# A change to a kernel

A Trainium2 kernel in raw Bass. Each change is traced through the code before it is run; then its result is given, and at the end why.

## The inputs

From the reference program:

~~~python
D_MODEL = 1024
BATCH = 1
SEQ = 1024
DEPTH = 2
DEC_BATCH = 8
DEC_SEQ = 8
PAST_LEN = 1024
PAGE_SIZE = 128
N_A = (DEPTH + 1) // 2
N_C = DEPTH // 2
HD = 64
H_A = (D_MODEL // 2) // HD
KVH = 2
HPG = H_A // KVH
L_CMP = 32
L_SEL = 64
N_SEL = 8
WINDOW = 512
ROPE_THETA = 10000.0
Q_BLOCK = 128
FORCE_BONUS = 1.0e4
NEG_INF = -1.0e30
TINY = 1.0e-30
C_B = D_MODEL // 2
CONV_W = 31
D_C = D_MODEL
POOL_WINDOWS = (2, 4, 8, 16)
N_POOL_GROUPS = 4
G_C = D_C // N_POOL_GROUPS
POOL_HIST = max(POOL_WINDOWS) - 1
D_FF = int(math.ceil(8 * D_MODEL / 3 / 256)) * 256
ALPHA = (2 * DEPTH) ** 0.25
BETA = (8 * DEPTH) ** -0.25
Q_COLS = H_A * HD
KV_COLS = KVH * HD
GATE_COLS = 3 * H_A
IN_A = Q_COLS + 6 * KV_COLS + GATE_COLS + 2 * C_B
OUT_A = Q_COLS + C_B
kernel_name = 'nsa_conformer_pool_deepnorm_step'
~~~

The reference program's inputs, by name, type and shape:

~~~text
x_prompt: float32 [1, 1024, 1024]
x_sample: float32 [8, 8, 1024]
cache_kv: float32 [1, 80, 128, 4, 2, 64]
state_win: float32 [1, 8, 512, 2, 2, 64]
state_conv: float32 [1, 8, 30, 512]
state_pool: float32 [1, 8, 15, 1024]
page_table: int32 [8, 8]
w_in_a: float32 [1, 1024, 2328]
w_cmp_k: float32 [1, 32, 64, 64]
pe_cmp_k: float32 [1, 32, 64]
w_cmp_v: float32 [1, 32, 64, 64]
pe_cmp_v: float32 [1, 32, 64]
conv_w: float32 [1, 31, 512]
conv_b: float32 [1, 512]
conv_ln_g: float32 [1, 512]
conv_ln_b: float32 [1, 512]
w_out_a: float32 [1, 1024, 1024]
w_in_c: float32 [1, 1024, 1024]
w_grp_c: float32 [1, 4, 256, 256]
scale_c: float32 [1, 1024]
w_out_c: float32 [1, 1024, 1024]
ln1_g: float32 [2, 1024]
ln1_b: float32 [2, 1024]
ln2_g: float32 [2, 1024]
ln2_b: float32 [2, 1024]
w1: float32 [2, 1024, 2816]
w3: float32 [2, 1024, 2816]
w2: float32 [2, 2816, 1024]
~~~

## The kernel

This version passes the check below. Parts that the changes do not touch are left out, as marked.

~~~python
from contextlib import ExitStack
import concourse.bass as bass
from concourse import mybir
F32 = mybir.dt.float32
F32R = mybir.dt.float32r
I32 = mybir.dt.int32
ACT = mybir.ActivationFunctionType
ALU = mybir.AluOpType
AX = mybir.AxisListType
P = 128
D = 1024
KT = D // P
NP_TOK = 1024
SB, SS = 8, 8
T = NP_TOK + SB * SS
CH = 364
NCH = 3
TP = CH * NCH
LAST = NP_TOK - 2 * CH
# ... lines 20 to 27 left out
FG = FT // 2
NB = 32
PAGES = 8
JOB = 32
# ... lines 32 to 35 left out
EPS = 1e-5
SCALE = HD ** -0.5
ALPHA = 4 ** 0.25
TAKEN = -3.0e38
W_HIST = 512
PH = 15
PUP = PH + NP_TOK
PUS = PH + SS
PUW = PUP + SB * PUS
# ... lines 45 to 47 left out
N_IN = len(IN_ORDER)
N_FFN = 3 * FT
AT_IN, AT_OUT = 0, N_IN
AT_F0 = AT_OUT + KT
AT_INC = AT_F0 + N_FFN
AT_GRP = AT_INC + KT
AT_OUTC = AT_GRP + 2
# ... lines 55 to 63 left out
PR_SC = PR_CN + 4
PR_LN = PR_SC + 8
PR_N = PR_LN + 64
# ... lines 67 to 77 left out
def build(nc, xT, wst, params, consts, att_c, smp_c, cosT, sinT, pe_t, cw_k, cw_v, hist_c, hist_p, invc,
# ... lines 79 to 81 left out
    def place(name, shape, dt, at):
        return nc.alloc_sbuf_tensor_at(name, shape, dt, offset=at)
    def size(*dims):
        n = 4
        for d in dims:
            n *= d
        return -(-n // 32) * 32
    def region(n):
        at = base[0]
        base[0] += n
        return at
    r_x = region(2 * size(KT, TP))
    r_y = region(size(KT, TP))
# ... lines 95 to 101 stand in the diff
    Y = place("Y", [P, KT, TP], F32, r_y)
    XRAW = place("XRAW", [P, KT, TP], F32, r_y)
    RAW = place("RAW", [P, RING, 1024], F32, r_w)
    WH = place("WH", [P, RING, 1024], F32R, r_w + size(RING, 1024))
    WL = place("WL", [P, RING, 1024], F32R, r_w + 2 * size(RING, 1024))
    CST = place("CST", [P, 3, P], F32, r_c)
    PR = place("PR", [P, PR_N], F32, r_c + size(3 * P))
    ident, ones_d, ones_c = CST[:, 0, :], CST[:, 1, :], CST[:, 2, :]
# ... lines 110 to 165 left out
    ST = scratch("ST", [P, 288])
# ... lines 167 to 169 left out
    def ffn_t(name, shape, dt=F32):
        t = place(name, shape, dt, f[0])
        f[0] += size(*shape[1:])
        return t
# ... lines 174 to 190 stand in the diff
    with ctx:
        PS = ctx.enter_context(nc.psum_tensor("PS", [P, 8, 512], F32))
        def sem(name):
            return ctx.enter_context(nc.semaphore(name))
# ... lines 195 to 197 left out
        w_free = sem("w_free")
# ... lines 199 to 202 left out
        full = {s: sem(f"full_{s}") for s in ("in", "out", "f0", "inc", "grp", "outc", "f1")}
        free = {s: sem(f"free_{s}") for s in ("in", "out", "inc", "grp", "outc")}
        set_free = {s: [sem(f"set_free_{s}_{q}") for q in range(2)] for s in ("f0", "f1")}
# ... lines 206 to 213 left out
        dv = sem("dv")
# ... lines 215 to 234 left out
        s_pv, s_mixed, s_outT, s_ms = sem("s_pv"), sem("s_mixed"), sem("s_outT"), sem("s_ms")
        ms_hi = sem("ms_hi")
        ln_in, ln_mean, ln_cent, ln_sq = sem("ln_in"), sem("ln_mean"), sem("ln_cent"), sem("ln_sq")
# ... lines 238 to 243 stand in the diff
        q_hi, q_lo = sem("q_hi"), sem("q_lo")
        cv_hi, cv_lo = sem("cv_hi"), sem("cv_lo")
        p_t0, p_t1, p_c0, p_c1 = sem("p_t0"), sem("p_t1"), sem("p_c0"), sem("p_c1")
        p_pv, p_mixed = sem("p_pv"), sem("p_mixed")
        p_ot, p_ohi, p_olo = sem("p_ot"), sem("p_ohi"), sem("p_olo")
        silu_done = [sem("silu_done0"), sem("silu_done1")]
        ht_done = [sem("ht_done0"), sem("ht_done1")]
        hh_done = [sem("hh_done0"), sem("hh_done1")]
        hl_done = [sem("hl_done0"), sem("hl_done1")]
        y_full = [sem("y_full0"), sem("y_full1")]
        y_free = [sem("y_free0"), sem("y_free1")]
        x_again = sem("x_again")
        up_zero, up_in, d_done, dh_done, dl_done, zh_done, zl_done = (
            sem("up_zero"), sem("up_in"), sem("d_done"), sem("dh_done"), sem("dl_done"), sem("zh_done"), sem("zl_done"))
        hp_loaded = sem("hp_loaded")
        inv_loaded = sem("inv_loaded")
        stored = sem("stored")
# ... lines 261 to 281 left out
        GU = 1 + 2 * R
        SPLITS = [(QT[:, r, :], QH[:, r, :], QL[:, r, :]) for r in range(R)] + \
# ... lines 284 to 302 left out
        def page_loads(eng, job, part):
            n, b = JOB // 2, job % 2
            for i0 in range(0, n, BATCH):
                at = JOB * b + n * part + i0
# ... lines 307 to 322 left out
        def _(sp):
# ... lines 324 to 357 left out
            for bb in range(2):
                for g in range(G):
                    for r in range(R):
                        at = 32 * (2 * bb + g) + r * SS
# ... lines 362 to 366 left out
            def sample_pages(gi):
                b2 = gi % 2
                for i0 in range(0, 2 * PAGES, BATCH):
                    at = 2 * PAGES * gi + i0
# ... lines 371 to 401 left out
        def _(pe):
            pe.sem_inc(w_free, RING)
            used = [0]
            def passes(out, w, x, start, stop):
                mm = pe.matmul(out, w[0], x[0], start=start, stop=False)
                if used[0]:
                    mm.then_inc(w_free, used[0])
# ... lines 409 to 413 left out
            def tile(n, s, bank_set, st, col=0, ks=range(KT), release=True, x_wait=False):
                pe.wait_ge(w_split, n + (1 + RING))
                for c in range(NCH):
                    for q, k in enumerate(ks):
                        if x_wait and c == 0:
                            pe.wait_ge(x_split, k + 1)
                        mm = passes(PS[:, 3 * bank_set + c, 0:CH], weight(s, col + q * P),
                                    (XH[:, k, c * CH:(c + 1) * CH], XL[:, k, c * CH:(c + 1) * CH]),
                                    q == 0, q == len(ks) - 1)
                mm.then_inc(full[st], 1)
                if release:
                    used[0] += 1
# ... lines 426 to 443 stand in the diff
                    done = 2
                else:
                    pe.wait_ge(free[st], 1)
                    tile(n0, n0 % RING, 0, st, x_wait=(st == "in"))
                    done = 1
                loops = (count - done) // 6
                if loops > 1:
                    first_of = done
                    with pe.Fori(0, loops) as it:
                        for j in range(6):
                            one(it * 6 + (first_of + j), (n0 + first_of + j) % RING, first_of + j)
# ... lines 455 to 460 stand in the diff
                    mm = pe.matmul(PS[:, c, 0:CH], ones, src[:, k, c * CH:(c + 1) * CH], start=(k == 0), stop=(k == nk - 1))
                    if k == 0 and used[0]:
                        mm.then_inc(w_free, used[0])
                        used[0] = 0
                mm.then_inc(ln_mean, 1)
            def var(sq, ones, nk, b, c):
                pe.wait_ge(ln_sq, b + c + 1)
                for k in range(nk):
                    mm = pe.matmul(PS[:, 3 + c, 0:CH], ones, sq[:, k, :], start=(k == 0), stop=(k == nk - 1))
                mm.then_inc(ln_var, 1)
# ... lines 471 to 473 left out
                for c in range(NCH):
                    var(SQC, ones_c, CT, 0, c)
            def wide_mean(L, c):
# ... lines 477 to 490 stand in the diff
            project("in", AT_IN, N_IN)
            pe.wait_ge(c_loaded, 5 * 16)
# ... lines 493 to 496 left out
            pe.wait_ge(free["in"], 2 + N_IN)
# ... lines 498 to 532 left out
            for gi in range(4):
                b2 = gi % 2
                def pairs():
                    for bb in range(2):
                        for g in range(G):
                            j = 2 * bb + g
                            at = NP_TOK + (2 * gi + bb) * SS
# ... lines 540 to 605 left out
            def scores(n):
# ... lines 607 to 615 left out
                else:
                    q = [t[feat, r, i * P:(i + 1) * P] for t in (QH, QL)]
                    keys = [t[kind == "win"] for t in (KH, KL)]
                    for h in range(-(-nk // 4)):
                        w = min(4, nk - 4 * h) * P
                        at = (k0 + 4 * h) * P
# ... lines 622 to 685 left out
            values(len(units) - 1)
            turn_out(QT_N - 1, len(units))
# ... lines 688 to 694 stand in the diff
                    tile(n, s, bank_set, st)
                def second(n, s, it, last=False):
                    pe.wait_ge(w_split, n + (2 + RING))
                    for q in range(2):
                        pe.wait_ge(hl_done[q], it + layer * FG)
                    order = [(m, c) for c in range(NCH) for m in range(KT)] if last else \
                        [(m, c) for m in range(KT) for c in range(NCH)]
                    for e, (m, c) in enumerate(order):
                        if last and e == KT + 2:
# ... lines 704 to 710 stand in the diff
                                        (HH[:, q, c * CH:(c + 1) * CH], HL[:, q, c * CH:(c + 1) * CH]),
                                        q == 0, q == 1)
                        mm.then_inc(y_full[e % 2], 1)
                    used[0] += 2
                for q in range(2):
                    pe.wait_ge(set_free[st][q], 1)
                two_tiles(st, n0, 2 * layer + 1)
                for q in range(2, 4):
                    hidden(n0 + q, (n0 + q) % RING, q % 2, q // 2)
                with pe.Fori(1, FG) as it:
                    at = 6 * it - 2
                    for q in range(2):
                        hidden(at + (n0 + q), (n0 + 4 + q) % RING, q, it * 2)
                    second(at + (n0 + 2), (n0 + 6) % RING, it)
                    for q in range(2):
# ... lines 726 to 733 stand in the diff
                n, g = AT_GRP + e // 2, POOL_ORDER[2 * e] // 2
                pe.wait_ge(dl_done, 2 * e + 2)
                for m in range(2):
                    pe.wait_ge(free["grp"], 2 * e + m + 1)
# ... lines 738 to 746 stand in the diff
            for s in free.values():
                act.sem_inc(s, 2)
            for s in set_free.values():
                act.sem_inc(s[0], 1)
            def banks(s):
                return PS[:, 3 * s:3 * s + 3, 0:CH]
            def chunks(ap):
                return ap.rearrange("p (c t) -> p c t", c=NCH)
            for s in range(RING):
                act.dma_start(RAW[:, s, :], wst[s]).then_inc(raw_loaded[s], 16)
            for k in range(KT):
                act.wait_ge(x_loaded[k], 16)
                act.activation(XH[:, k, :], XRAW[:, k, :], ACT.Copy).then_inc(x_hi, 1)
            rots = sgs = 0
            act.wait_ge(hist_loaded, 16 * CT)
            for n, name in enumerate(IN_ORDER):
                src = banks(n % 2)
                act.wait_ge(full["in"], n + 1)
# ... lines 765 to 852 left out
            def split_high(n):
                src, hi, _ = SPLITS[n]
                act.activation(hi, src, ACT.Copy).then_inc(q_hi, 1)
            def conv_norm():
# ... lines 857 to 860 left out
                for c in range(NCH):
                    act.wait_ge(ln_cent, c + 1)
                    if c:
                        act.wait_ge(ln_var, c)
                    act.activation(SQC[:, :, :], CA[:, :, c * CH:(c + 1) * CH], ACT.Square).then_inc(ln_sq, 1)
                    split_high(R + c)
# ... lines 867 to 912 stand in the diff
            def exps(n):
                i, g, kind, r, k0, nk = units[n]
                act.wait_ge(p_masked, n + 1)
                at = 208 + 8 * (n // GU % 2) + 4 * (kind == "sel") + r
                act.activation(PB[:, n % 2, 0:nk * P], PB[:, n % 2, 0:nk * P], ACT.Exp, bias=ST[:, 224 + n % 2:225 + n % 2],
                               scale=-1.0, accum_out=ST[:, at:at + 1]).then_inc(p_exp, 1)
            def cmp_exps(n):
                act.wait_ge(p_cin, n // GU + 1)
                act.activation(ST[:, 0:P], ST[:, 0:P], ACT.Exp, scale=SCALE).then_inc(p_cexp, 1)
            def second_half(n):
                if units[n][5] > first[n]:
# ... lines 924 to 926 left out
                    act.activation(PTB[:, n % 2, first[n] * P:units[n][5] * P], PS[:, 5, 0:(units[n][5] - first[n]) * P],
                                   ACT.Copy).then_inc(p_c1, 1)
            def out_high(i):
                act.wait_ge(p_ot, i + 1)
                act.activation(XH[:, 0:4, i * P:(i + 1) * P], PS[:, 5, :].rearrange("p (r q) -> p r q", r=R), ACT.Copy).then_inc(p_ohi, 1)
# ... lines 932 to 941 left out
            for c in range(CT):
                act.activation(CA[:, c, :], CA[:, c, :], ACT.Silu).then_inc(cv_act, 1)
            act.wait_ge(cv_act, CT)
            act.wait_ge(p_pv, len(units))
# ... lines 946 to 990 stand in the diff
                act.wait_ge(full["inc"], KT)
                act.activation(XH[:, m, 0:NP_TOK], UP[:, m, PH:PUP], ACT.Copy).then_inc(dh_done, 1)
                act.activation(XH[:, m, NP_TOK:T].rearrange("p (b s) -> p b s", b=SB),
                               UP[:, m, PUP:].rearrange("p (b u) -> p b u", b=SB)[:, :, PH:], ACT.Copy).then_inc(dh_done, 1)
# ... lines 995 to 1003 stand in the diff
            act.wait_ge(stored, 16 * (1 + 1 + NCH))
            act.wait_ge(kv_stored, 9 * 16)
        @block.vector
        def _(dve):
            chain = [0]
            def link(ins):
                chain[0] += 1
                ins.then_inc(dv, 1)
                dve.wait_ge(dv, chain[0])
            def banks(s):
                return PS[:, 3 * s:3 * s + 3, 0:CH]
            def chunks(ap):
                return ap.rearrange("p (c t) -> p c t", c=NCH)
            for s in set_free.values():
                dve.sem_inc(s[1], 1)
            dve.memset(UE[:, :, 0:CW - 1], 0.0).then_inc(ue_zeroed, 1)
            for k in range(KT):
                dve.wait_ge(x_hi, k + 1)
                dve.tensor_tensor(XL[:, k, :], XRAW[:, k, :], XHf[:, k, :], ALU.subtract).then_inc(x_split, 1)
# ... lines 1023 to 1087 left out
            for kind in range(2):
                bias = ST[:, 250 + kind:251 + kind]
# ... lines 1090 to 1102 left out
            for gi in range(4):
# ... lines 1104 to 1146 left out
                for g in range(G):
                    for bb in range(2):
                        at = (2 * gi + bb) * SS
# ... lines 1150 to 1152 left out
            def centre(x, nk, b, c):
                dve.wait_ge(ln_mean, b + c + 1)
                mean = PS[:, c:c + 1, 0:CH].to_broadcast([P, nk, CH])
                dve.tensor_tensor(x, x, mean, ALU.subtract).then_inc(ln_cent, 1)
            def conv_norm():
                for c in range(NCH):
                    centre(CA[:, :, c * CH:(c + 1) * CH], CT, 0, c)
                for n, (src, hi, lo) in enumerate(SPLITS):
                    dve.wait_ge(q_hi, n + 1)
                    dve.tensor_tensor(lo, src, hi.bitcast(F32), ALU.subtract).then_inc(q_lo, 1)
                for c in range(NCH):
                    dve.wait_ge(ln_var, c + 1)
                    dve.tensor_scalar(RSC[:, c, :], PS[:, 3 + c, 0:CH], EPS, None, ALU.add).then_inc(ln_ve, 1)
                dve.wait_ge(ln_cent, NCH)
            def conv_scale(step):
                c, part = step // CONV_STEPS, step % CONV_STEPS
                x = CA[:, :, c * CH:(c + 1) * CH]
                if part == 0:
                    dve.wait_ge(ln_sqrt, c + 1)
                    link(dve.reciprocal(RSC[:, c, :], RSC[:, c, :]))
                elif part == 1:
                    link(dve.tensor_tensor(x, x, RSC[:, c:c + 1, :].to_broadcast([P, CT, CH]), ALU.mult))
                else:
                    for k in range(CT):
                        dve.tensor_scalar(x[:, k, :], x[:, k, :], PR[:, PR_CG + k:PR_CG + k + 1], PR[:, PR_CN + k:PR_CN + k + 1],
                                          ALU.mult, ALU.add).then_inc(dv, 1)
# ... lines 1179 to 1220 stand in the diff
            dve.wait_ge(ms_hi, 1)
            link(dve.tensor_tensor(XL[:, 0:4, NP_TOK:T], MS[:, :, :], XHf[:, 0:4, NP_TOK:T], ALU.subtract))
            link(dve.memset(XH[:, 0:4, T:TP].bitcast(F32), 0.0))
            link(dve.memset(XL[:, 0:4, T:TP].bitcast(F32), 0.0))
            def cmp_probs(n):
# ... lines 1226 to 1233 left out
                dve.tensor_tensor(sc, PS[:, b, 0:P].rearrange("p (r n) -> p r n", r=R),
                                  cma[:, None, :].to_broadcast([P, R, NB]), ALU.add).then_inc(p_masked, 1)
                dve.wait_ge(p_masked, n + 1)
                link(dve.tensor_reduce(ST[:, 128:132], sc, AX.X, ALU.max))
                dve.tensor_tensor(sc, sc, ST[:, 128:132, None].to_broadcast([P, R, NB]), ALU.subtract).then_inc(p_cin, 1)
# ... lines 1239 to 1327 left out
            for c in range(CT):
                dve.wait_ge(cv_hi, c + 1)
                dve.tensor_tensor(XL[:, 4 + c, :], CA[:, c, :], XHf[:, 4 + c, :], ALU.subtract).then_inc(cv_lo, 1)
            out_low(QT_N - 1)
            def residual(st, ln):
# ... lines 1333 to 1352 stand in the diff
                    order = [(m, c) for c in range(NCH) for m in range(KT)] if last else \
                        [(m, c) for m in range(KT) for c in range(NCH)]
# ... lines 1355 to 1362 stand in the diff
                        if first_time:
                            ins = dve.scalar_tensor_tensor(out=y, in0=y, scalar=ALPHA, in1=acc, op0=ALU.mult, op1=ALU.add)
                        else:
                            ins = dve.tensor_tensor(y, y, acc, ALU.add)
                        ins.then_inc(y_free[e % 2], 1)
                        if last and m == KT - 1:
# ... lines 1369 to 1383 stand in the diff
                    dve.wait_ge(y_free[1], it * 12 + (1 - 12 + 12 * pairs_done[0]))
                    step(it, False)
                for q in range(2):
                    dve.wait_ge(y_free[q], 1 + 12 * (FG - 1 + pairs_done[0]))
                L = 2 * (pairs_done[0] // FG) + 2
                sums(FG, False, last=True)
                pairs_done[0] += FG
            for q in range(2):
# ... lines 1392 to 1407 stand in the diff
                    lo = 2 * w - 1
                    link(dve.tensor_tensor(dst[:, lo:], src[:, lo:], src[:, lo - w:PUW - w], ALU.add))
                    src, w = dst, 2 * w
                link(dve.tensor_tensor(src[:, PH:PH + 16], src[:, PH:PH + 16], INV[:, group, :], ALU.mult))
                for lo, hi in ((PH, PUP), (PUP + PH, PUW)):
                    dve.scalar_tensor_tensor(out=UP[:, m, lo:hi], in0=src[:, lo:hi], scalar=1.0 / w, in1=UP[:, m, lo:hi],
                                             op0=ALU.mult, op1=ALU.subtract).then_inc(d_done, 1)
                dve.wait_ge(d_done, 2 * e + 2)
            for e, m in enumerate(POOL_ORDER):
                dve.wait_ge(dh_done, 2 * e + 2)
                link(dve.tensor_tensor(XL[:, m, 0:NP_TOK], UP[:, m, PH:PUP], XHf[:, m, 0:NP_TOK], ALU.subtract))
                dve.tensor_tensor(XL[:, m, NP_TOK:T].rearrange("p (b s) -> p b s", b=SB),
                                  UP[:, m, PUP:].rearrange("p (b u) -> p b u", b=SB)[:, :, PH:],
                                  XHf[:, m, NP_TOK:T].rearrange("p (b s) -> p b s", b=SB), ALU.subtract).then_inc(dl_done, 1)
            for e, m in enumerate(POOL_ORDER):
                dve.wait_ge(zh_done, e + 1)
                dve.scalar_tensor_tensor(out=chunks(XL[:, m, :]), in0=banks(e % 2), scalar=PR[:, PR_SC + m:PR_SC + m + 1],
# ... lines 1425 to 1435 stand in the diff
    c = {}
    eye = np.eye(P, dtype=f)
    c["consts"] = np.stack([eye, np.full((P, P), 1.0 / D, f), np.full((P, P), 1.0 / (CT * P), f)], 1)
# ... lines 1439 to 1460 left out
    pair, tok = q // 32, q % SS
# ... lines 1462 to 1563 left out
~~~

## The check

Each version is built for the chip and then run in the instruction-level simulator with its race detector on. The run must end, and the outputs must be finite and agree with the reference within bounds. A version can fail by a data race, a semaphore race, a deadlock, NaN or inf, wrong values, a read of memory that it has not written, or a refusal by the build. The simulator fills memory that was never written with NaN and refuses most reads of bytes that still belong to an earlier tile.

## Change 1, to the kernel above

~~~diff
--- before.py
+++ after.py
@@ -95,7 +95,7 @@
     r_w = region(3 * size(RING, 1024))
     r_c = region(size(3 * P) + size(PR_N))
     r_f = base[0]
-    end = nc.sbuf_usable_end
+    end = nc.sbuf_usable_end // 32 * 32
     XH = place("XH", [P, KT, TP], F32R, r_x)
     XL = place("XL", [P, KT, TP], F32R, r_x + size(KT, TP))
     XHf, XLf = XH[:, :, :].bitcast(F32), XL[:, :, :].bitcast(F32)
@@ -174,17 +174,21 @@
     HH = ffn_t("HH", [P, 2, TP], F32R)
     HL = ffn_t("HL", [P, 2, TP], F32R)
     HHf = HH[:, :, :].bitcast(F32)
+    A1 = ffn_t("A1", [P, TP])
+    A3 = ffn_t("A3", [P, TP])
     SL = ffn_t("SL", [P, TP])
     HT = ffn_t("HT", [P, 2, TP])
     SQ = ffn_t("SQ", [P, KT, CH])
-    RS = ffn_t("RS", [P, 2, CH])
-    assert f[0] <= end
+    assert f[0] <= end - size(NCH, CH) - size(KT)
+    RS = place("RS", [P, NCH, CH], F32, end - size(NCH, CH) - size(KT))
+    CB = place("CB", [P, KT], F32, end - size(KT))
+    SQU = place("SQU", [P, KT, CH], F32, end - size(NCH, CH) - size(KT) - size(KT, CH))
     UP = place("UP", [P, KT, PUW], F32, r_f)
     s_at = r_f + size(KT, PUW)
     SUM = place("SUM", [P, 2, PUW], F32, s_at)
-    POUT = place("POUT", [P, KT, 9, PH], F32, s_at + size(2, PUW))
-    INV = place("INV", [P, 4, 16], F32, s_at + size(2, PUW) + size(KT, 9, PH))
-    assert s_at + size(2, PUW) + size(KT, 9, PH) + 256 <= end
+    INV = place("INV", [P, 4, 16], F32, s_at + size(2, PUW))
+    POUT = place("POUT", [P, KT, 9, PH], F32, s_at + size(2, PUW) + 256)
+    assert s_at + size(2, PUW) + size(KT, 9, PH) + 256 <= end - size(NCH, CH) - size(KT)
     SQC = place("SQC", [P, CT, CH], F32, pb_at)
     RSC = place("RSC", [P, NCH, CH], F32, r_t + 3 * size(TP))
     gsc = nc.dram_tensor("gate_bounce", (SB * SS, 24), F32, kind="Internal").ap()
@@ -238,6 +242,9 @@
         ln_var, ln_ve, ln_sqrt, ln_norm, ln_hi, ln_x = (sem("ln_var"), sem("ln_ve"), sem("ln_sqrt"), sem("ln_norm"),
                                                  sem("ln_hi"), sem("ln_x"))
         cv_act = sem("cv_act")
+        res_done, wn_cent, rs_done, pad_ones = sem("res_done"), sem("wn_cent"), sem("rs_done"), sem("pad_ones")
+        cb_done, up_scaled = sem("cb_done"), sem("up_scaled")
+        a1_done, a3_done = [sem("a1_done0"), sem("a1_done1")], sem("a3_done")
         wn_scaled, wn_hi, wn_lo, wn_y = sem("wn_scaled"), sem("wn_hi"), sem("wn_lo"), sem("wn_y")
         p_scores, p_masked, p_exp = sem("p_scores"), sem("p_masked"), sem("p_exp")
         p_cin, p_cexp, p_cpc = sem("p_cin"), sem("p_cexp"), sem("p_cpc")
@@ -426,18 +433,24 @@
             def two_tiles(st, n0, L):
                 pe.wait_ge(w_split, n0 + 2 + RING)
                 for c in range(NCH):
-                    pe.wait_ge(wn_lo, KT * (NCH * (L - 1) + c + 1))
+                    pe.wait_ge(wn_lo, (KT * NCH + 1) * (L - 1) + KT * (c + 1) + (c == NCH - 1))
                     for q in range(2):
                         for k in range(KT):
                             mm = passes(PS[:, 3 * q + c, 0:CH], weight((n0 + q) % RING, k * P),
                                         (XH[:, k, c * CH:(c + 1) * CH], XL[:, k, c * CH:(c + 1) * CH]), k == 0, k == KT - 1)
                         if c == NCH - 1:
                             mm.then_inc(full[st], 1)
+                            if q == 0:
+                                late_var(L, c)
+                    if c < NCH - 1:
+                        late_var(L, c)
                 used[0] += 2
-            def project(st, n0, count, after_norm=None):
+            def project(st, n0, count, after_norm=None, mean_of=None):
                 def one(n, s, q):
                     pe.wait_ge(free[st], n + 1)
                     tile(n0 + n, s, q % 2, st)
+                    if mean_of:
+                        early_mean(mean_of, n - 1)
                 if after_norm:
                     pe.wait_ge(free[st], 2)
                     two_tiles(st, n0, after_norm)
@@ -455,6 +468,33 @@
                     done += 6 * loops
                 for n in range(done, count):
                     one(n, (n0 + n) % RING, n)
+                if mean_of:
+                    early_mean(mean_of, count - 1)
+                    late_mean(mean_of)
+            def early_mean(L, m):
+                pe.wait_ge(res_done, KT * (L // 2) + m + 1)
+                for c in range(2):
+                    mm = pe.matmul(PS[:, 6 + c, 0:CH], ones_d, Y[:, m, c * CH:(c + 1) * CH], start=(m == 0), stop=(m == KT - 1))
+                    if used[0] and m < KT - 1:
+                        mm.then_inc(w_free, used[0])
+                        used[0] = 0
+                    if m == KT - 1:
+                        mm.then_inc(ln_mean, 1)
+            def late_mean(L):
+                for k in range(KT):
+                    mm = pe.matmul(PS[:, 2, 0:CH], ones_d, Y[:, k, 2 * CH:3 * CH], start=(k == 0), stop=(k == KT - 1))
+                    if k == 0 and used[0]:
+                        mm.then_inc(w_free, used[0])
+                        used[0] = 0
+                mm.then_inc(ln_mean, 1)
+            def late_var(L, c):
+                pe.wait_ge(ln_sq, NCH * L + c + 1)
+                if c == 2:
+                    pe.wait_ge(ln_ve, NCH * L + 1)
+                sq = SQU if L == 2 else SQ
+                for k in range(KT):
+                    mm = pe.matmul(PS[:, 6 + c % 2, 0:CH], ones_d, sq[:, k, :], start=(k == 0), stop=(k == KT - 1))
+                mm.then_inc(ln_var, 1)
             def mean(src, ones, nk, b, c):
                 pe.wait_ge(ln_in, b + c + 1)
                 for k in range(nk):
@@ -477,14 +517,11 @@
                 mean(Y, ones_d, KT, NCH * L, c)
             def wide_var(L, c):
                 var(SQ, ones_d, KT, NCH * L, c)
-            def norm_start(L):
-                wide_mean(L, 0)
-                wide_mean(L, 1)
-                wide_var(L, 0)
             def norm_rest(L):
                 wide_mean(L, 2)
-                wide_var(L, 1)
-                wide_var(L, 2)
+                if L == 4:
+                    wide_var(L, 1)
+                    wide_var(L, 2)
             def keep_warm(count, bank):
                 for _ in range(count):
                     pe.matmul(PS[:, bank, 0:3 * P], ident, CST[:, :, :].rearrange("p a n -> p (a n)"), start=True, stop=True)
@@ -688,7 +725,7 @@
             pe.wait_ge(p_olo, QT_N)
             pe.wait_ge(p_mixed, 2 * QT_N)
             pe.wait_ge(cv_lo, CT)
-            project("out", AT_OUT, KT)
+            project("out", AT_OUT, KT, mean_of=1)
             def ffn(st, layer, n0):
                 def hidden(n, s, bank_set, use):
                     pe.wait_ge(set_free[st][bank_set], use + 1)
@@ -704,7 +741,8 @@
                             wide_mean(2 * layer + 2, 0)
                         if last and e == 2 * KT + 2:
                             wide_mean(2 * layer + 2, 1)
-                            wide_var(2 * layer + 2, 0)
+                            if layer == 1:
+                                wide_var(2 * layer + 2, 0)
                         pe.wait_ge(y_free[e % 2], it * 12 + (e // 2 - 12 + 1 + 12 * FG * layer))
                         for q in range(2):
                             mm = passes(PS[:, 6 + e % 2, 0:CH], weight((s + q) % RING, m * P),
@@ -726,8 +764,6 @@
                         hidden(at + (n0 + 4 + q), (n0 + 8 + q) % RING, q, it * 2 + 1)
                 second(n0 + N_FFN - 2, (n0 + N_FFN - 2) % RING, FG, last=True)
                 norm_rest(2 * layer + 2)
-            norm_start(1)
-            norm_rest(1)
             ffn("f0", 0, AT_F0)
             project("inc", AT_INC, KT, after_norm=2)
             for e in range(4):
@@ -738,9 +774,7 @@
                     tile(n, n % RING, m, "grp", col=(e % 2) * 512 + m * 256, ks=range(2 * g, 2 * g + 2),
                          release=(e % 2 == 1 and m == 1))
             pe.wait_ge(zl_done, 8)
-            project("outc", AT_OUTC, KT)
-            norm_start(3)
-            norm_rest(3)
+            project("outc", AT_OUTC, KT, mean_of=3)
             ffn("f1", 1, AT_F1)
         @block.scalar
         def _(act):
@@ -867,46 +901,52 @@
                 for c in range(NCH):
                     act.wait_ge(ln_ve, c + 1)
                     act.activation(RSC[:, c, :], RSC[:, c, :], ACT.Sqrt).then_inc(ln_sqrt, 1)
-            def wide_norm(L, g_at, last=False):
+            def norm_high(L, g_at, before_last=None):
+                b, gain = NCH * L, PR_LN + g_at
+                bias = gain + KT
+                sq = SQU if L == 2 else SQ
+                for c in range(NCH):
+                    hi = min((c + 1) * CH, T)
+                    if c == NCH - 1:
+                        if before_last:
+                            before_last()
+                        act.activation(XH[:, :, T:T + 1], PR[:, bias:bias + KT, None], ACT.Copy).then_inc(wn_hi, 1)
+                    for k in range(KT):
+                        if k % 4 == 0:
+                            act.wait_ge(wn_cent, 2 * (NCH * (L - 1) + c) + k // 4 + 1)
+                        act.activation(XH[:, k, c * CH:hi], Y[:, k, c * CH:hi], ACT.Identity,
+                                       scale=PR[:, gain + k:gain + k + 1]).then_inc(wn_hi, 1)
+                    if c:
+                        act.wait_ge(ln_var, b + c)
+                    act.activation(sq[:, :, :], Y[:, :, c * CH:(c + 1) * CH], ACT.Square).then_inc(ln_sq, 1)
+                for c in range(NCH):
+                    act.wait_ge(ln_ve, b + c + 1)
+                    act.activation(RS[:, c, :], RS[:, c, :], ACT.Sqrt).then_inc(ln_sqrt, 1)
+            def norm_whole(L, g_at, c):
+                bias = PR_LN + g_at + KT
+                for k in range(KT):
+                    act.wait_ge(wn_scaled, KT * (NCH * (L - 1) + c) + k + 1)
+                    y = Y[:, k, c * CH:(c + 1) * CH]
+                    act.activation(y, y, ACT.Identity, bias=PR[:, bias + k:bias + k + 1]).then_inc(wn_y, 1)
+            def last_norm(L, g_at):
                 b = NCH * L
-                bias = PR_LN + g_at + KT
                 def square(c):
-                    act.wait_ge(ln_cent, b + c + 1)
-                    act.wait_ge(ln_var, b + c)
+                    act.wait_ge(wn_cent, 2 * (NCH * (L - 1) + c) + 2)
+                    if c:
+                        act.wait_ge(ln_var, b + c)
                     act.activation(SQ[:, :, :], Y[:, :, c * CH:(c + 1) * CH], ACT.Square).then_inc(ln_sq, 1)
                 def root(c):
                     act.wait_ge(ln_ve, b + c + 1)
-                    act.activation(RS[:, c % 2, :], RS[:, c % 2, :], ACT.Sqrt).then_inc(ln_sqrt, 1)
-                def high(c):
-                    for k in range(KT):
-                        act.wait_ge(wn_scaled, KT * (b - NCH + c) + k + 1)
-                        act.activation(XH[:, k, c * CH:(c + 1) * CH], Y[:, k, c * CH:(c + 1) * CH], ACT.Identity,
-                                       bias=PR[:, bias + k:bias + k + 1]).then_inc(wn_hi, 1)
-                def whole(c):
-                    for k in range(KT):
-                        act.wait_ge(wn_scaled if last else wn_lo, KT * ((b - NCH) + c) + k + 1)
-                        y = Y[:, k, c * CH:(c + 1) * CH]
-                        act.activation(y, y, ACT.Identity, bias=PR[:, bias + k:bias + k + 1]).then_inc(wn_y, 1)
+                    act.activation(RS[:, c, :], RS[:, c, :], ACT.Sqrt).then_inc(ln_sqrt, 1)
                 square(0)
                 square(1)
                 root(0)
-                if last:
-                    square(2)
-                    whole(0)
-                    root(1)
-                    whole(1)
-                    root(2)
-                    whole(2)
-                    return
-                high(0)
                 square(2)
+                norm_whole(L, g_at, 0)
                 root(1)
-                whole(0)
-                high(1)
+                norm_whole(L, g_at, 1)
                 root(2)
-                whole(1)
-                high(2)
-                whole(2)
+                norm_whole(L, g_at, 2)
             conv_norm()
             act.wait_ge(s_ms, 4)
             act.activation(XH[:, 0:4, NP_TOK:T], MS[:, :, :], ACT.Copy).then_inc(ms_hi, 1)
@@ -946,45 +986,47 @@
             for c in range(CT):
                 act.activation(XH[:, 4 + c, :], CA[:, c, :], ACT.Copy).then_inc(cv_hi, 1)
             out_high(QT_N - 1)
-            def ffn(st):
-                def pair(it, first_pair):
-                    for q in range(2):
-                        act.wait_ge(full[st], it * 4 + (2 * q + 1))
-                        if q or not first_pair:
-                            act.wait_ge(ht_done[1 - q], it * 1 + q + ht_base[0])
-                        act.activation(chunks(SL[:, :]), banks(0), ACT.Silu).then_inc(silu_done[q], 1)
-                        act.wait_ge(silu_done[q], it + (1 + ht_base[0]))
-                        act.sem_inc(set_free[st][0], 1)
-                        act.wait_ge(ht_done[q], it + (1 + ht_base[0]))
-                        if not first_pair:
-                            act.wait_ge(y_full[1], it * 12 + 12 * ht_base[0])
-                        act.activation(HH[:, q, :], HT[:, q, :], ACT.Copy).then_inc(hh_done[q], 1)
-                pair(0, True)
+            def ffn(st, L, g_at):
+                def pair(it, q, first_pair):
+                    act.wait_ge(a1_done[q], it + (1 + ht_base[0]))
+                    if q or not first_pair:
+                        act.wait_ge(ht_done[1 - q], it * 1 + q + ht_base[0])
+                    act.activation(SL[:, :], A1[:, :], ACT.Silu, bias=A1[:, T:T + 1]).then_inc(silu_done[q], 1)
+                    act.wait_ge(ht_done[q], it + (1 + ht_base[0]))
+                    if not first_pair:
+                        act.wait_ge(y_full[1], it * 12 + 12 * ht_base[0])
+                    act.activation(HH[:, q, :], HT[:, q, :], ACT.Copy).then_inc(hh_done[q], 1)
+                pair(0, 0, True)
+                norm_whole(L, g_at, 0)
+                pair(0, 1, True)
+                norm_whole(L, g_at, 1)
+                norm_whole(L, g_at, 2)
                 with act.Fori(1, FG) as it:
-                    pair(it, False)
+                    pair(it, 0, False)
+                    pair(it, 1, False)
                 ht_base[0] += FG
             ht_base = [0]
-            wide_norm(1, 0)
-            ffn("f0")
-            wide_norm(2, 16)
-            act.wait_ge(wn_lo, KT * NCH * 2)
-            for m in range(KT):
-                act.dma_start(UP[:, m, PUP:].rearrange("p (b u) -> p b u", b=SB)[:, :, 0:PH],
-                              hist_p[:, m]).then_inc(hp_loaded, 16)
-            act.dma_start(INV[:, :, :], invc).then_inc(inv_loaded, 16)
+            norm_high(1, 0)
+            ffn("f0", 1, 0)
+            def pool_loads():
+                act.wait_ge(ln_mean, NCH * 3)
+                for m in range(KT):
+                    act.dma_start(UP[:, m, PUP:].rearrange("p (b u) -> p b u", b=SB)[:, :, 0:PH],
+                                  hist_p[:, m]).then_inc(hp_loaded, 16)
+                act.dma_start(INV[:, :, :], invc).then_inc(inv_loaded, 16)
+            norm_high(2, 16, pool_loads)
             act.wait_ge(hp_loaded, 16 * KT)
             for e, m in enumerate(POOL_ORDER):
-                src = banks(e % 2)
-                act.wait_ge(full["inc"], e + 1)
-                act.activation(UP[:, m, PH:PH + 2 * CH].rearrange("p (c t) -> p c t", c=2), src[:, 0:2, :], ACT.Copy).then_inc(up_in, 1)
-                act.activation(UP[:, m, PH + 2 * CH:PUP], src[:, 2, 0:LAST], ACT.Copy).then_inc(up_in, 1)
-                act.activation(UP[:, m, PUP:].rearrange("p (b u) -> p b u", b=SB)[:, :, PH:],
-                               src[:, 2, LAST:LAST + SB * SS].rearrange("p (b s) -> p b s", b=SB), ACT.Copy).then_inc(up_in, 1)
-                act.wait_ge(up_in, 5 * e + 3)
-                act.sem_inc(free["inc"], 1)
+                act.wait_ge(cb_done, e + 1)
+                act.wait_ge(up_scaled, 3 * e + 3)
+                u = UP[:, m, PH:PUP]
+                act.activation(u, u, ACT.Identity, bias=CB[:, m:m + 1]).then_inc(up_in, 1)
+                u = UP[:, m, PUP:].rearrange("p (b u) -> p b u", b=SB)[:, :, PH:]
+                act.activation(u, u, ACT.Identity, bias=CB[:, m:m + 1]).then_inc(up_in, 1)
+                act.wait_ge(up_in, 4 * e + 2)
                 act.activation(POUT[:, m, 0, :], UP[:, m, NP_TOK:PUP], ACT.Copy).then_inc(up_in, 1)
                 act.activation(POUT[:, m, 1:, :], UP[:, m, PUP:].rearrange("p (b u) -> p b u", b=SB)[:, :, SS:], ACT.Copy).then_inc(up_in, 1)
-            act.wait_ge(up_in, 5 * KT)
+            act.wait_ge(up_in, 4 * KT)
             act.dma_start(poolT, POUT[:, :, :, :]).then_inc(stored, 16)
             for e, m in enumerate(POOL_ORDER):
                 act.wait_ge(d_done, 2 * (e + 1))
@@ -995,9 +1037,11 @@
             for e, m in enumerate(POOL_ORDER):
                 act.wait_ge(full["grp"], 2 * (e // 2) + 2)
                 act.activation(chunks(XH[:, m, :]), banks(e % 2), ACT.Identity, scale=PR[:, PR_SC + m:PR_SC + m + 1]).then_inc(zh_done, 1)
-            wide_norm(3, 32)
-            ffn("f1")
-            wide_norm(4, 48, last=True)
+            for c in range(NCH):
+                norm_whole(2, 16, c)
+            norm_high(3, 32)
+            ffn("f1", 3, 32)
+            last_norm(4, 48)
             for c in range(NCH):
                 act.wait_ge(wn_y, KT * (3 * NCH + c + 1))
                 act.dma_start(yT[:, :, c * CH:(c + 1) * CH], Y[:, :, c * CH:(c + 1) * CH]).then_inc(stored, 16)
@@ -1179,42 +1223,66 @@
                     chain[0] += CT
                     dve.wait_ge(dv, chain[0])
                     dve.sem_inc(ln_norm, 1)
+            def centre_half(L, c, h):
+                if h == 0:
+                    dve.wait_ge(ln_mean, NCH * L + c + 1)
+                bank = 6 + c if L % 2 and c < 2 else c
+                y = Y[:, 4 * h:4 * h + 4, c * CH:(c + 1) * CH]
+                dve.tensor_tensor(y, y, PS[:, bank:bank + 1, 0:CH].to_broadcast([P, 4, CH]), ALU.subtract).then_inc(wn_cent, 1)
             def wide_centre(L, c):
-                centre(Y[:, :, c * CH:(c + 1) * CH], KT, NCH * L, c)
-            def wide_norm(L, g_at, started=False, last=False):
-                b = NCH * L
-                gain, bias = PR_LN + g_at, PR_LN + g_at + KT
-                def plus_eps(c):
-                    dve.wait_ge(ln_var, b + c + 1)
-                    dve.tensor_scalar(RS[:, c % 2, :], PS[:, 3 + c, 0:CH], EPS, None, ALU.add).then_inc(ln_ve, 1)
-                def scale(c):
-                    dve.wait_ge(ln_sqrt, b + c + 1)
-                    link(dve.reciprocal(RS[:, c % 2, :], RS[:, c % 2, :]))
-                    dve.wait_ge(ln_cent, b + c + 1)
-                    for k in range(KT):
-                        y = Y[:, k, c * CH:(c + 1) * CH]
-                        dve.scalar_tensor_tensor(out=y, in0=y, scalar=PR[:, gain + k:gain + k + 1], in1=RS[:, c % 2, :],
-                                                 op0=ALU.mult, op1=ALU.mult).then_inc(wn_scaled, 1)
-                def low(c):
-                    dve.wait_ge(wn_scaled, KT * (b - NCH + c + 1))
-                    for k in range(KT):
-                        at = slice(c * CH, (c + 1) * CH)
-                        dve.wait_ge(wn_hi, KT * (b - NCH + c) + k + 1)
-                        dve.scalar_tensor_tensor(out=XL[:, k, at], in0=Y[:, k, at], scalar=PR[:, bias + k:bias + k + 1],
-                                                 in1=XHf[:, k, at], op0=ALU.add, op1=ALU.subtract).then_inc(wn_lo, 1)
-                if not started:
-                    wide_centre(L, 0)
-                    wide_centre(L, 1)
-                plus_eps(0)
-                scale(0)
+                centre_half(L, c, 0)
+                centre_half(L, c, 1)
+            def low(L, g_at, c, k):
+                gain = PR_LN + g_at
+                bias = gain + KT
+                n_hi = (KT * NCH + 1) * (L - 1) + KT * c + (c == NCH - 1)
+                at = slice(c * CH, min((c + 1) * CH, T))
+                if c == NCH - 1 and k == 0:
+                    dve.wait_ge(wn_hi, n_hi)
+                    dve.tensor_tensor(XL[:, :, T:T + 1], PR[:, bias:bias + KT, None], XHf[:, :, T:T + 1], ALU.subtract).then_inc(wn_lo, 1)
+                if k % 4 == 0:
+                    dve.wait_ge(wn_cent, 2 * (NCH * (L - 1) + c) + k // 4 + 1)
+                dve.wait_ge(wn_hi, n_hi + k + 1)
+                dve.scalar_tensor_tensor(out=XL[:, k, at], in0=Y[:, k, at], scalar=PR[:, gain + k:gain + k + 1],
+                                         in1=XHf[:, k, at], op0=ALU.mult, op1=ALU.subtract).then_inc(wn_lo, 1)
+            def plus_eps(L, c):
+                dve.wait_ge(ln_var, NCH * L + c + 1)
+                bank = 3 + c if L == 4 else 6 + c % 2
+                dve.tensor_scalar(RS[:, c, 0:min(CH, T - c * CH)], PS[:, bank, 0:min(CH, T - c * CH)], EPS, None, ALU.add).then_inc(ln_ve, 1)
+            def over(L, c):
+                dve.wait_ge(ln_sqrt, NCH * L + c + 1)
+                r = RS[:, c, 0:min(CH, T - c * CH)]
+                link(dve.reciprocal(r, r))
+            def scale(L, g_at, c):
+                gain = PR_LN + g_at
+                for k in range(KT):
+                    y = Y[:, k, c * CH:(c + 1) * CH]
+                    dve.scalar_tensor_tensor(out=y, in0=y, scalar=PR[:, gain + k:gain + k + 1], in1=RS[:, c, :],
+                                             op0=ALU.mult, op1=ALU.mult).then_inc(wn_scaled, 1)
+            pieces = [(c, k) for c in range(NCH) for k in range(-2, KT)]
+            def piece(L, g_at, c, k):
+                if k < 0:
+                    centre_half(L, c, k + 2)
+                else:
+                    low(L, g_at, c, k)
+            def norm_low(L, g_at, done=0):
+                for c, k in pieces[done:]:
+                    piece(L, g_at, c, k)
+                dve.memset(RS[:, NCH - 1, T - (NCH - 1) * CH:CH], 1.0).then_inc(pad_ones, 1)
+                dve.wait_ge(pad_ones, L)
+                for c in range(NCH):
+                    plus_eps(L, c)
+                for c in range(NCH):
+                    over(L, c)
+            def last_norm(L, g_at):
+                plus_eps(L, 0)
+                over(L, 0)
+                scale(L, g_at, 0)
                 wide_centre(L, 2)
-                for c in range(NCH):
-                    if c + 1 < NCH:
-                        plus_eps(c + 1)
-                    if not last:
-                        low(c)
-                    if c + 1 < NCH:
-                        scale(c + 1)
+                for c in range(1, NCH):
+                    plus_eps(L, c)
+                    over(L, c)
+                    scale(L, g_at, c)
             dve.wait_ge(s_exp, 8)
             dve.sem_inc(ln_in, NCH)
             conv_norm()
@@ -1333,20 +1401,26 @@
                 for m in range(KT):
                     dve.wait_ge(full[st], m + 1)
                     y = chunks(Y[:, m, :])
-                    dve.scalar_tensor_tensor(out=y, in0=y, scalar=ALPHA, in1=banks(m % 2), op0=ALU.mult, op1=ALU.add).then_inc(dv, 1)
-                    chain[0] += 1
-                    dve.wait_ge(dv, chain[0])
+                    dve.scalar_tensor_tensor(out=y, in0=y, scalar=ALPHA, in1=banks(m % 2), op0=ALU.mult, op1=ALU.add).then_inc(res_done, 1)
+                    dve.wait_ge(res_done, KT * (ln // 2) + m + 1)
                     dve.sem_inc(free[st], 1)
                 dve.sem_inc(ln_in, NCH)
             pairs_done = [0]
-            def ffn(st):
+            def ffn(st, ln, g_at):
                 def hidden(it, q):
+                    dve.wait_ge(full[st], it * 4 + (2 * q + 1))
+                    dve.tensor_tensor(chunks(A1[:, :]), banks(0), RS[:, :, :], ALU.mult).then_inc(a1_done[q], 1)
+                    dve.wait_ge(a1_done[q], it + (1 + pairs_done[0]))
+                    dve.sem_inc(set_free[st][0], 1)
                     dve.wait_ge(full[st], it * 4 + (2 * q + 2))
+                    dve.tensor_tensor(chunks(A3[:, :]), banks(1), RS[:, :, :], ALU.mult).then_inc(a3_done, 1)
+                    dve.wait_ge(a3_done, it * 2 + (q + 1 + 2 * pairs_done[0]))
+                    dve.sem_inc(set_free[st][1], 1)
                     dve.wait_ge(silu_done[q], it + (1 + pairs_done[0]))
-                    dve.tensor_tensor(chunks(HT[:, q, :]), chunks(SL[:, :]), banks(1), ALU.mult).then_inc(ht_done[q], 1)
+                    dve.scalar_tensor_tensor(out=HT[:, q, :], in0=A3[:, :], scalar=A3[:, T:T + 1], in1=SL[:, :],
+                                             op0=ALU.add, op1=ALU.mult).then_inc(ht_done[q], 1)
                     dve.wait_ge(ht_done[q], it + (1 + pairs_done[0]))
-                    dve.sem_inc(set_free[st][1], 1)
-                def low(it, q):
+                def hidden_low(it, q):
                     dve.wait_ge(hh_done[q], it + (1 + pairs_done[0]))
                     dve.tensor_tensor(HL[:, q, :], HT[:, q, :], HHf[:, q, :], ALU.subtract).then_inc(hl_done[q], 1)
                 def sums(it, first_time, last=False):
@@ -1355,8 +1429,10 @@
                     if first_time:
                         dve.wait_ge(wn_y, KT * NCH * (2 * (pairs_done[0] // FG) + 1))
                     for e, (m, c) in enumerate(order):
-                        if last and e in (KT + 2, 2 * KT + 2):
-                            wide_centre(L, c - 1)
+                        if last and L == 4 and c and m in (3, 4):
+                            centre_half(L, c - 1, m - 3)
+                        if last and L == 2 and e >= KT + 3:
+                            piece(L, 16, *pieces[e - KT - 3])
                         y = Y[:, m, c * CH:(c + 1) * CH]
                         acc = PS[:, 6 + e % 2, 0:CH]
                         dve.wait_ge(y_full[e % 2], it * 12 + (e // 2 - 12 + 1 + 12 * pairs_done[0]))
@@ -1369,15 +1445,19 @@
                             for q in range(2):
                                 dve.wait_ge(y_free[q], 1 + 12 * (FG - 1 + pairs_done[0]) + (KT // 2) * (c + 1))
                             dve.sem_inc(ln_in, 1)
-                for q in range(2):
-                    hidden(0, q)
-                    low(0, q)
+                hidden(0, 0)
+                hidden_low(0, 0)
+                scale(ln, g_at, 0)
+                hidden(0, 1)
+                hidden_low(0, 1)
+                scale(ln, g_at, 1)
+                scale(ln, g_at, 2)
                 def step(it, first_time):
                     hidden(it, 0)
                     sums(it, first_time)
-                    low(it, 0)
+                    hidden_low(it, 0)
                     hidden(it, 1)
-                    low(it, 1)
+                    hidden_low(it, 1)
                 step(1, True)
                 with dve.Fori(2, FG) as it:
                     dve.wait_ge(y_free[0], it * 12 + (1 - 12 + 12 * pairs_done[0]))
@@ -1392,16 +1472,28 @@
                 dve.sem_inc(y_free[q], 1)
             dve.wait_ge(x_again, 16 * KT)
             residual("out", 1)
-            wide_norm(1, 0)
-            ffn("f0")
-            wide_norm(2, 16, started=True)
+            norm_low(1, 0)
+            ffn("f0", 1, 0)
+            norm_low(2, 16, (NCH - 1) * KT - 3)
             dve.memset(UP[:, :, 0:PH], 0.0).then_inc(up_zero, 1)
             dve.wait_ge(up_zero, 1)
             dve.wait_ge(hp_loaded, 16 * KT)
             dve.wait_ge(inv_loaded, 16)
             for e, m in enumerate(POOL_ORDER):
                 group = m // 2
-                dve.wait_ge(up_in, 5 * e + 5)
+                dve.wait_ge(full["inc"], e + 1)
+                acc = banks(e % 2)
+                dve.tensor_tensor(UP[:, m, PH:PH + 2 * CH].rearrange("p (c t) -> p c t", c=2), acc[:, 0:2, :],
+                                  RS[:, 0:2, :], ALU.mult).then_inc(up_scaled, 1)
+                dve.tensor_tensor(UP[:, m, PH + 2 * CH:PUP], acc[:, 2, 0:LAST], RS[:, 2, 0:LAST], ALU.mult).then_inc(up_scaled, 1)
+                dve.tensor_tensor(UP[:, m, PUP:].rearrange("p (b u) -> p b u", b=SB)[:, :, PH:],
+                                  acc[:, 2, LAST:LAST + SB * SS].rearrange("p (b s) -> p b s", b=SB),
+                                  RS[:, 2, LAST:LAST + SB * SS].rearrange("p (b s) -> p b s", b=SB), ALU.mult).then_inc(up_scaled, 1)
+                dve.tensor_copy(CB[:, m:m + 1], acc[:, 2, LAST + SB * SS:LAST + SB * SS + 1]).then_inc(cb_done, 1)
+                dve.wait_ge(up_scaled, 3 * e + 3)
+                dve.wait_ge(cb_done, e + 1)
+                dve.sem_inc(free["inc"], 1)
+                dve.wait_ge(up_in, 4 * e + 4)
                 src, w = UP[:, m, :], 1
                 for s in range(group + 1):
                     dst = SUM[:, s % 2, :]
@@ -1425,11 +1517,13 @@
                                          in1=chunks(XHf[:, m, :]), op0=ALU.mult, op1=ALU.subtract).then_inc(zl_done, 1)
                 dve.wait_ge(zl_done, e + 1)
                 dve.sem_inc(free["grp"], 1)
+            for c in range(NCH):
+                scale(2, 16, c)
             dve.wait_ge(wn_y, KT * NCH * 2)
             residual("outc", 3)
-            wide_norm(3, 32)
-            ffn("f1")
-            wide_norm(4, 48, started=True, last=True)
+            norm_low(3, 32)
+            ffn("f1", 3, 32)
+            last_norm(4, 48)
 def constants():
     import numpy as np
     f = np.float32
~~~

### Trace

1. Hunks in order.
- Layout: `end` rounded to 32. New `A1`, `A3` before `SL`. `RS` becomes three chunks at the top of SBUF, with `CB` above it and `SQU` below it. `INV` moves in front of `POUT`. Asserts change.
- Semaphores: `res_done`, `wn_cent`, `rs_done`, `pad_ones`, `cb_done`, `up_scaled`, `a1_done`, `a3_done`.
- PE: `two_tiles` waits on new `wn_lo` counts and issues `late_var` (banks 6, 7). `project` gains `early_mean` (banks 6, 7) and `late_mean` (bank 2). `norm_start` goes, and `norm_rest` and `second` are trimmed.
- ACT: `norm_high`, `norm_whole`, `last_norm`; the FFN applies silu from `A1`; the pool stage adds `CB` in place; `pool_loads` moves into the norm.
- DVE: `centre_half`, `low`, `plus_eps`, `over`, `scale`, `pieces`. The FFN evacuates PSUM times `RS`, the pool does the same, and the scaling of Y is postponed.

2. Do the `wn_lo` and `wn_hi` counts agree? One norm gives 8·3+1 = 25 of each. For L=1, `two_tiles` waits 8, 16, 25. For L=3 it waits 58, 66, 75. In `low`, c=2 has n_hi = 17, since the bias column comes after 16 highs; the bias piece waits 17 and k=0 waits 18. ACT writes the bias column first in c=2. The counts agree.

3. Can the norm deadlock? ACT writes the c=1 highs before waiting `ln_var, b+1`, and `late_var(L,0)` needs only `ln_sq` b+1. PE then takes c=1 at `wn_lo` 16, runs `late_var(L,1)`, and c=2 follows at 25. `late_var(L,2)` waits `ln_sq` 3L+3 and `ln_ve` 3L+1. DVE's `plus_eps(L,0)` follows `norm_low`, whose last inputs ACT wrote before its square 2. No cycle forms. The `ln_ve` wait also protects bank 6, which holds the first variance.

4. Banks 6 and 7 for the odd norms: the early means land there, and `centre_half` picks `6 + c if L % 2 and c < 2`. `late_var(L,0)` overwrites bank 6 only after `ln_sq`, which follows both `wn_cent` halves. `late_mean` writes bank 2 after `early_mean` has waited for `res_done` 8 (16 at L=3), so the residual's read of tile 6 is over. For L=2, could DVE still be reading bank 6 at e=22? `wide_mean(2,2)` first waits `ln_in` 9, which DVE raises after both `y_free` totals. That closes it.

5. `early_mean` in `project`: count 8, done 1, loops = 1, so no Fori is made and m is a Python integer running 0 to 7. `ln_mean` gets two increments at m=7 and one from `late_mean`, three in all. `w_free` is skipped at m=7, and `late_mean` pays it at k=0.

6. Pieces in the last `sums` for L=2: e = 11..23 takes pieces 0..12, and `norm_low(2, 16, 13)` resumes there ((3−1)·8−3 = 13). At e=21 the c=1 centring needs `wide_mean(2,1)`, which PE issues before e=18. The low at e=23 needs ACT's c=1 highs, which follow square 0 without a variance wait. No block is found. For L=4 the halves run at m=3, 4 of c=1, 2, after PE's means at e=10 and 18.

7. FFN start: DVE does `hidden(0,0)`, low, scale 0, then `hidden(0,1)`. ACT does pair 0, `norm_whole` 0, pair 1, `norm_whole` 1, 2. Silu for q=1 follows `wn_y` of chunk 0, which needs only scale 0. Nothing waits in a circle. `sums(1, True)` waits `wn_y` 24, then 72 in the second layer, matching L=1, 2, 3.

8. Values: column T = 1088 of XH/XL carries beta, and `RS[:, 2, 360:364]` is 1.0. So `A1[:, T:T+1]` is W·beta and the rest is rs·W(gain·xc). The sum is the normalised projection. Columns 1089..1091 keep earlier finite data. `A1` as ACT bias and `A3` as DVE pointer scalar are [P,1] SBUF operands starting in the same quadrant, so they are legal.

9. Pool waits: ACT needs `up_scaled` 3e+3 and `cb_done` e+1, then raises `up_in` to 4e+2 and, after the POUT copies, 4e+4. DVE waits 4e+4. `pool_loads` waits `ln_mean` 9, so PE's HH/HL reads are complete before UP is filled over them.

10. Bytes of the overlaid layouts. The FFN run as offsets from its start: HH 0–8736, HL –17472, A1 (4368 padded to 4384) –21856, A3 –26240, SL –30624, HT –39360, SQ 11648 long, –51008. The pool run from `r_f`: UP 8·1223·4 = 39136, SUM 9792 to 48928, INV to 49184, POUT 4320 to 53504. The start value of `f` is left out; with `r_f`, the name given to that region, SQ now overlaps POUT over 49184–51008. A later start still leaves an overlap unless it is at least 14144 bytes later.

11. Did the earlier layout overlap there? Without A1 and A3, SQ ended at 42240 and the old RS at 45152, while POUT began at 48928. It did not, so under that start no wait on the pool store was needed before SQ was rewritten.

12. Who orders the new overlap? ACT issues `act.dma_start(poolT, POUT[:, :, :, :]).then_inc(stored, 16)`. Later `norm_high(3, 32)` writes `sq[:, :, :]`, which is SQ for L=3; plane 7 lies at 49552–51008, inside POUT. The ACT lines between are the d_done/dh loop, the zh loop, `norm_whole(2, ...)` and `norm_high(3, 32)`. None waits on `stored`; the only printed wait is the final `act.wait_ge(stored, 16 * (1 + 1 + NCH))`. Could the ACT queue order them? The Trainium skill's DMA page says a DMA's data movement is signalled only by its full completion count, so issue order on ACT does not mean the source has been read. DVE and PE show no wait on `stored` on this path either. A DMA read of POUT and an ACT write of the same bytes are unordered.

13. Other overlays: SQU against POUT is closed, because DVE finishes `plus_eps(2,2)`, hence `late_var(2,2)`, before the first pool evacuation. With about 144 KB in front of `r_f` at RING 3, the space looks sufficient, though the total cannot be formed exactly.

14. Forecast: the counts, banks and arithmetic close. The fault is the pool store still reading POUT while the third norm's squares rewrite those bytes as SQ. It is unordered on every schedule, given an FFN start at `r_f`. A happens-before detector should report a data race; the remaining doubt is that start and the omitted SP lines.

Verdict before the run: it fails with a data race (chance of passing: 21 in 100).

### Result

The version failed with a data race.

~~~text
RaceCondition: Single-core race (core 0)
WRITE(SQ_110) without proper synchronization with prior op READ(POUT_117) that updates stored to 32, but this WRITE only waited on stored >= 16. The prior op is SDMA packets on HWDGE queue of Activation (qActDynamicHW) engines 0,1,2,3,4,5,6,7,8,9,10,11,12,13,14,15 (#83 on engine 0).
Prior Instruction I-12772 : ACT DMACopy wait:S[up_in]>=32 out=[dt.float32@poolT_set:[[1080, 128], [1, 1080]]] in=[dt.float32@POUT_117_set:[[1080, 128], [1, 1080]]] queue=qActDynamicHW mode=Copy oob_is_err=True cce_op=AluOpType.bypass single_packet=False ant_dge_precooked=True  update:S[stored]+=16
Current Instruction I-12879 : ACT Activation out=[dt.float32@SQ_110_set:[[2912, 128], [1, 2912]]] in=[dt.float32@Y_51_set:[[8736, 128], [1092, 8], [1, 364]], 0, 1, 0] func=ActivationFunctionType.Square  update:S[ln_sq]++1
~~~

## Trying a fix

Step 12 found this fault, over the bytes of step 10: the prior `READ(POUT_117)` is the `poolT` store that takes `stored` to 32, and `WRITE(SQ_110)` is a square in `norm_high(3, 32)`, covered only to 16. ACT must wait for the full 32 first.

~~~diff
--- before.py
+++ after.py
@@ -1040,4 +1040,5 @@
             for c in range(NCH):
                 norm_whole(2, 16, c)
+            act.wait_ge(stored, 16 * 2)
             norm_high(3, 32)
             ffn("f1", 3, 32)
~~~

The wait counts the earlier store and the pool store, both issued before it, while the `yT` stores come after, so 32 means that POUT has been read and no circle can form. Only ACT writes SQ, and `last_norm(4, 48)` follows on the same engine. HT ends below POUT. The remaining risk is a second fault in the second FFN or fourth norm, which the stopped run never reached; their counts and banks agree. Chance of passing: 86 in 100.

The patched version passed the check.

The pass confirms that waiting for the pool store's full count removes the reported race, and that no second fault appears in the second FFN or the fourth norm; the patched version was not run on a chip. It cures the fault. The wait stands a little earlier than it must: it also holds the chunk 0 writes of XH, which touch no byte of POUT. The line of the earlier store is left out, so "both issued before it" was a guess when it was written; the message bears it out, since the square was already covered to 16 and the pool store takes `stored` to 32.

## Why change 1 failed

A wait for the full completion count shows that a DMA has finished with its source; that ACT issued the store before the square does not. The rule comes from the Trainium skill's page on DMA. Before the change the layout itself was the protection: SQ ended below the start of POUT, so no wait was needed. On a chip the hazard is real by that rule, but many ACT instructions lie between, and whether `poolT` would come out corrupted was not tried.

The trace in hindsight. Step 12 decided it, on the overlap summed in step 10. One detail of step 5 is false, without effect on the verdict: `late_mean` has no `w_free` to pay, because tile 7's release is already paid by the `early_mean` call for m=6 that follows that tile in `one`, so nothing is left at m=7 or at k=0. The byte sums recount. Step 10 rested on the left-out start of `f`; the result settles that the buffers overlap. Step 13's 144 KB rested on a guess that RING is 3, a value not printed; the build got past the space assert. The doubt about omitted SP lines is settled too: none ordered the pair. The patched version passes with one added wait on ACT.

To carry over. When a buffer is inserted, moved or enlarged in one of two layouts that share bytes, re-add the offsets of every buffer that moves, and for each new overlap check that every earlier access to the other layout's tile is ordered before the first write of the new one. Where that access is a DMA, look for a wait that covers its full completion.
